# Interleaving the first two gate/up rounds of the feed-forward phase across the tensor, scalar and vector engines

A Trainium2 kernel in raw Bass, reviewed for correctness before it was run.

## The reference

~~~python
import jax, jax.numpy as jnp
from jax import lax
import numpy as np
D_MODEL = 1024
BATCH = 1
SEQ = 1024
DEPTH = 2
CHUNK = 64
HEAD_DIM = 64
N_MIXERS = 2
SWA_Q_HEADS = 16
SWA_KV_HEADS = 4
SWA_WINDOW = 128
SWA_WIN_CHUNKS = SWA_WINDOW // CHUNK
FOX_HEADS = 16
FOX_QBLOCK = 128
D_FF = -(-8 * D_MODEL // (3 * 256)) * 256
ROPE_THETA = 10000.0
RMS_EPS = 1e-6
NEG_INF = -1e30
N_A_LAYERS = (DEPTH + 1) // 2
N_B_LAYERS = DEPTH // 2
kernel_name = "hybrid_swa_sink_fox_trunk"
def _rmsnorm(x, g):
    xf = x.astype(jnp.float32)
    y = xf * lax.rsqrt(jnp.mean(xf * xf, axis=-1, keepdims=True) + RMS_EPS)
    return (y * g.astype(jnp.float32)).astype(x.dtype)
def _rope_tables(seq_len):
    half = HEAD_DIM // 2
    inv_freq = ROPE_THETA ** (-jnp.arange(half, dtype=jnp.float32) / half)
    ang = jnp.arange(seq_len, dtype=jnp.float32)[:, None] * inv_freq[None, :]
    return jnp.cos(ang), jnp.sin(ang)
def _rope(t, cos, sin):
    half = HEAD_DIM // 2
    tf = t.astype(jnp.float32)
    t1, t2 = tf[..., :half], tf[..., half:]
    c = cos[None, :, None, :]
    s = sin[None, :, None, :]
    return jnp.concatenate([t1 * c - t2 * s, t2 * c + t1 * s], axis=-1).astype(t.dtype)
def _chunk_band(t, n_back):
    pad = ((0, 0),) * (t.ndim - 2)
    parts = []
    for p in range(n_back, 0, -1):
        parts.append(jnp.pad(t, ((0, 0), (p, 0)) + pad)[:, :-p])
    parts.append(t)
    return jnp.concatenate(parts, axis=2)
def _swa_sink_mixer(h, w_in, sinks, w_out, cos, sin):
    B, S, _ = h.shape
    nc = S // CHUNK
    G = SWA_Q_HEADS // SWA_KV_HEADS
    n_back = SWA_WIN_CHUNKS - 1
    qkv = h @ w_in
    q, k, v = jnp.split(qkv, [SWA_Q_HEADS * HEAD_DIM, (SWA_Q_HEADS + SWA_KV_HEADS) * HEAD_DIM], axis=-1)
    q = _rope(q.reshape(B, S, SWA_Q_HEADS, HEAD_DIM), cos, sin)
    k = _rope(k.reshape(B, S, SWA_KV_HEADS, HEAD_DIM), cos, sin)
    v = v.reshape(B, S, SWA_KV_HEADS, HEAD_DIM)
    q = q.reshape(B, nc, CHUNK, SWA_KV_HEADS, G, HEAD_DIM)
    kb = _chunk_band(k.reshape(B, nc, CHUNK, SWA_KV_HEADS, HEAD_DIM), n_back)
    vb = _chunk_band(v.reshape(B, nc, CHUNK, SWA_KV_HEADS, HEAD_DIM), n_back)
    logits = jnp.einsum('bcqhgd,bckhd->bchgqk', q, kb,
                        preferred_element_type=jnp.float32) * (HEAD_DIM ** -0.5)
    back = n_back - jnp.arange(SWA_WIN_CHUNKS * CHUNK) // CHUNK
    valid = jnp.arange(nc)[:, None] >= back[None, :]
    logits = jnp.where(valid[None, :, None, None, None, :], logits, NEG_INF)
    sink = jnp.broadcast_to(sinks.astype(jnp.float32).reshape(1, 1, SWA_KV_HEADS, G, 1, 1),
                            logits.shape[:-1] + (1,))
    probs = jax.nn.softmax(jnp.concatenate([logits, sink], axis=-1), axis=-1)[..., :-1]
    o = jnp.einsum('bchgqk,bckhd->bcqhgd', probs.astype(vb.dtype), vb)
    return o.reshape(B, S, SWA_Q_HEADS * HEAD_DIM) @ w_out
def _fox_mixer(h, w_in, f_bias, w_out):
    B, S, _ = h.shape
    HD = FOX_HEADS * HEAD_DIM
    nq = S // FOX_QBLOCK
    proj = h @ w_in
    q, k, v, f_logit = jnp.split(proj, [HD, 2 * HD, 3 * HD], axis=-1)
    q = q.reshape(B, S, FOX_HEADS, HEAD_DIM)
    k = k.reshape(B, S, FOX_HEADS, HEAD_DIM)
    v = v.reshape(B, S, FOX_HEADS, HEAD_DIM)
    log_f = jax.nn.log_sigmoid(f_logit.astype(jnp.float32) + f_bias.astype(jnp.float32))
    cum = jnp.cumsum(log_f, axis=1)
    cum_k = cum.transpose(0, 2, 1)
    q_blocks = q.reshape(B, nq, FOX_QBLOCK, FOX_HEADS, HEAD_DIM).transpose(1, 0, 2, 3, 4)
    c_blocks = cum.reshape(B, nq, FOX_QBLOCK, FOX_HEADS).transpose(1, 0, 3, 2)
    k_pos = jnp.arange(S)
    scale = HEAD_DIM ** -0.5
    def block(args):
        qb, cb, i = args
        s = jnp.einsum('bqhd,bkhd->bhqk', qb, k, preferred_element_type=jnp.float32) * scale
        s = s + cb[..., None] - cum_k[:, :, None, :]
        q_pos = i * FOX_QBLOCK + jnp.arange(FOX_QBLOCK)
        s = jnp.where((k_pos[None, :] <= q_pos[:, None])[None, None], s, NEG_INF)
        p = jax.nn.softmax(s, axis=-1)
        return jnp.einsum('bhqk,bkhd->bqhd', p.astype(v.dtype), v)
    o = lax.map(block, (q_blocks, c_blocks, jnp.arange(nq)))
    o = o.transpose(1, 0, 2, 3, 4).reshape(B, S, HD)
    return o @ w_out
def _swiglu(h, w_gate_up, w_down):
    gu = h @ w_gate_up
    g, u = jnp.split(gu, 2, axis=-1)
    return (jax.nn.silu(g) * u) @ w_down
def setup_inputs(seed: int = 0) -> dict:
    key = jax.random.key(seed)
    ks = jax.random.split(key, 16)
    f32 = jnp.float32
    D = D_MODEL
    swa_in_w = (SWA_Q_HEADS + 2 * SWA_KV_HEADS) * HEAD_DIM
    fox_in_w = 3 * FOX_HEADS * HEAD_DIM + FOX_HEADS
    x = jax.random.normal(ks[0], (BATCH, SEQ, D), f32)
    norm_mix = 1.0 + 0.05 * jax.random.normal(ks[1], (DEPTH, D), f32)
    norm_ffn = 1.0 + 0.05 * jax.random.normal(ks[2], (DEPTH, D), f32)
    swa_w_in = jax.random.normal(ks[3], (N_A_LAYERS, D, swa_in_w), f32) * D ** -0.5
    swa_sinks = jax.random.normal(ks[4], (N_A_LAYERS, SWA_Q_HEADS), f32)
    swa_w_out = jax.random.normal(ks[5], (N_A_LAYERS, SWA_Q_HEADS * HEAD_DIM, D), f32) * (SWA_Q_HEADS * HEAD_DIM) ** -0.5
    fox_w_in = jax.random.normal(ks[6], (N_B_LAYERS, D, fox_in_w), f32) * D ** -0.5
    fox_f_bias = (jnp.linspace(1.0, 6.0, FOX_HEADS, dtype=f32)[None, :]
                  + 0.1 * jax.random.normal(ks[7], (N_B_LAYERS, FOX_HEADS), f32))
    fox_w_out = jax.random.normal(ks[8], (N_B_LAYERS, FOX_HEADS * HEAD_DIM, D), f32) * (FOX_HEADS * HEAD_DIM) ** -0.5
    ffn_w_gate_up = jax.random.normal(ks[9], (DEPTH, D, 2 * D_FF), f32) * D ** -0.5
    ffn_w_down = jax.random.normal(ks[10], (DEPTH, D_FF, D), f32) * D_FF ** -0.5
    norm_final = 1.0 + 0.05 * jax.random.normal(ks[11], (D,), f32)
    return {"x": x, "norm_mix": norm_mix, "norm_ffn": norm_ffn,
            "swa_w_in": swa_w_in, "swa_sinks": swa_sinks, "swa_w_out": swa_w_out,
            "fox_w_in": fox_w_in, "fox_f_bias": fox_f_bias, "fox_w_out": fox_w_out,
            "ffn_w_gate_up": ffn_w_gate_up, "ffn_w_down": ffn_w_down,
            "norm_final": norm_final}
def reference(x, norm_mix, norm_ffn, swa_w_in, swa_sinks, swa_w_out,
              fox_w_in, fox_f_bias, fox_w_out, ffn_w_gate_up, ffn_w_down, norm_final):
    cos, sin = _rope_tables(x.shape[1])
    for i in range(DEPTH):
        h = _rmsnorm(x, norm_mix[i])
        j = i // N_MIXERS
        if i % N_MIXERS == 0:
            mix = _swa_sink_mixer(h, swa_w_in[j], swa_sinks[j], swa_w_out[j], cos, sin)
        else:
            mix = _fox_mixer(h, fox_w_in[j], fox_f_bias[j], fox_w_out[j])
        x = x + mix.astype(x.dtype)
        h = _rmsnorm(x, norm_ffn[i])
        x = x + _swiglu(h, ffn_w_gate_up[i], ffn_w_down[i]).astype(x.dtype)
    return _rmsnorm(x, norm_final)
_drawn_inputs = setup_inputs
def setup_inputs(seed=0):
    import zlib
    import numpy as np
    out = dict(_drawn_inputs(seed))
    spreads = {}
    factors = {'swa_sinks': 8.0}
    for name, (base, spread) in spreads.items():
        noise = np.random.default_rng([zlib.crc32(name.encode()), seed]).standard_normal(out[name].shape)
        drawn = base * np.exp(spread * noise) if base else spread * noise
        out[name] = __import__('jax').numpy.asarray(drawn.astype(out[name].dtype))
    for name, factor in factors.items():
        out[name] = (out[name] * factor).astype(out[name].dtype)
    return out
~~~

## The kernel before

This version passed the check below.

Parts that the change does not touch are left out, as marked.

~~~python
import numpy as np
from contextlib import ExitStack
import concourse.bass as bass
from concourse import mybir
FP32 = mybir.dt.float32
F32R = mybir.dt.float32r
BF16 = mybir.dt.bfloat16
ALU = mybir.AluOpType
ACT = mybir.ActivationFunctionType
AX = mybir.AxisListType
P = 128
SEQ = 1024
D = 1024
KD = D // P
TT = SEQ // P
HALF = SEQ // 2
HD = 64
CHUNK = 64
SWA_Q, SWA_KV = 16, 4
GQ = SWA_Q // SWA_KV
FOX_H = 16
D_FF = 2816
FT = D_FF // P
DG = 2
DSTEPS = 7 * DG
DP = 4 * DSTEPS
D_REST = FT - KD * DG
KH = KD // 2
SWA_IN = (SWA_Q + 2 * SWA_KV) * HD // P
SWA_V = SWA_KV * HD // P
FOX_IN = 2 * FOX_H * HD // P
EPS = 1e-6
SCALE = HD ** -0.5
BIG = 1e30
def trunk(nc, x, norm_mix, norm_ffn, swa_w_in, swa_sinks, swa_w_out, fox_w_in, fox_f_bias, fox_w_out,
          w_gate_up, w_down, norm_final, rope, masks, out):
    ctx = ExitStack()
    with ctx:
# ... lines 39 to 91 left out
        B_AT = (188, 172, 156, 140, 108, 132, 92)
        B_LO = (196, 180, 164, 148, 116, 124, 100)
# ... lines 94 to 101 left out
        SET_AT = (124, 132, 116, 172, 140, 148)
# ... lines 103 to 146 left out
        psum = nc.alloc_psum_tensor("psum", [P, 8 * HALF], FP32)
        bank = [psum[:, i * HALF:(i + 1) * HALF] for i in range(8)]
        x_scr = nc.dram_tensor("x_scr", [P, KD, SEQ], FP32).ap()
        fox_qk = [nc.dram_tensor(f"fox_qk_{w}", [2 * FOX_H * HD, SEQ], FP32).ap() for w in ("hi", "lo")]
        fox_v = nc.dram_tensor("fox_v", [FOX_H // 2 * P, TT, P], FP32).ap()
        hid_scr = nc.dram_tensor("hid_scr", [P, FT, SEQ], FP32).ap()
        t_scr = nc.dram_tensor("t_scr", [P, KH * DG, 4 * HALF], FP32).ap()
        cum_scr = nc.dram_tensor("cum_scr", [FOX_H, SEQ], FP32).ap()
        def sem(name):
            return ctx.enter_context(nc.semaphore(name))
# ... lines 157 to 247 left out
        C_END = C_F1 + KD
# ... lines 249 to 251 left out
        NP = 7
        P_BANK = (0, 2, 1, 3, 0, 1, 3)
        S_OF = {2: 0, 3: 1, 4: 2, 5: 3}
        D_PAIRS = (3, 0, 1, 2)
        D_SET_TICK = (33, 35, 37, 45, 51, 52)
        D_W_TICK = (53, 54)
        D_CHAIN = (0, 1, 0, 1, 1, 0, 1)
        D_BEFORE = {2: 0, 3: 1, 4: 3, 5: 2, 6: 4}
        D_TO = ((0, 0), (0, 0), (1, 1), (0, 1), (1, 1), (0, 1), (1, 0))
        D_SUM = {2: 0, 3: 1, 4: 2, 5: 3}
        D_SLOT = (0, 1, 2, 3, 0, 1, 2, 3, 0, 1, 2, 3, 0, 2)
        NORM_SEQ = {(0, None): 0, (1, 0): 1, (1, 1): 2, (2, None): 3, (3, 0): 4, (3, 1): 5, (4, None): 6}
        SQ_USED = (0, 14, 30, 44, 60)
# ... lines 265 to 270 left out
        def norm_cols(part):
            t = norm_tiles(part)
            return slice(t[0], t[-1] + 1)
        def prod_at(r, i):
            return (prod_a, 2 * r + i + 1) if i < 2 else (prod_b, 5 * r + i - 1)
        def prod_bank(q, i):
            return bank[4 * q + P_BANK[i]]
        def a_block(q, i):
# ... lines 279 to 361 left out
        SWA_EARLY = 2
        T_BANKS = (4, 5, 7)
        O_BANK = 6
# ... lines 365 to 369 left out
        N_CONST = 7
        NEWTON_STEPS = 6
        GATE_STEPS = 16
        def a_step(a, pi, i, last):
# ... lines 374 to 379 left out
            return 2 * (pi + ahead) + i // a.steps, i // a.steps, i % a.steps
        def a_done(a, pi, i, first):
            if i == 0:
                return None if first else (pi - 1 if a.fox else 2 * pi - 1, 1, a.steps - 1)
# ... lines 384 to 430 left out
        def _(sp):
# ... lines 432 to 481 left out
            def load_a(layer, j, q):
                r = FT * layer + j
                wait(sp, a_low, NP * (r - 1))
                sp.dma_start(a_raw[q][:, 0, :, :], strip(gu_view[layer], j)).then_inc(a_loaded[q], 16)
                sp.dma_start(a_raw[q][:, 1, :, :], strip(gu_view[layer], FT + j)).then_inc(a_loaded[q], 16)
# ... lines 487 to 509 left out
            def load_down(layer, c0, stored_x):
# ... lines 511 to 519 left out
                def load_block(n):
# ... lines 521 to 527 left out
                    if (m := d_last_use(n)) is None:
                        sp.wait_ge(*prod_at(last, D_SLOT[n]))
                    else:
                        sp.wait_ge(d_prod, base + 4 * (m + 1))
# ... lines 532 to 536 left out
                def load_x(i):
                    sp.dma_start(x_t[:, 2 * i:2 * i + 2, :], x_scr[:, 2 * i:2 * i + 2, :]).then_inc(x_ffn[i], 16)
                sp.wait_ge(a_low, NP * last)
                for w in range(2):
                    load_even(0, w)
# ... lines 542 to 544 left out
                store_hid(layer, FT - 2, 0)
                sp.wait_ge(a_low, NP * (last + 1))
                for w in range(2, 4):
                    load_even(0, w)
                load_x(2)
                for n in range(4):
                    load_block(n)
                sp.wait_ge(*prod_at(last, 4))
                for w in range(4):
                    load_odd(0, w)
# ... lines 555 to 558 left out
                load_x(1)
                sp.wait_ge(*prod_at(last, 6))
                for w in range(4):
                    load_odd(1, w)
# ... lines 563 to 680 left out
        def _(pool):
# ... lines 682 to 709 left out
            def weight_sums(r, q):
# ... lines 711 to 713 left out
                for n, (dst, in0, in1, op) in enumerate(((0, a10, a11, ALU.add), (1, a00, a10, ALU.subtract),
                                                         (2, a_sum[0][:, :, :], a00, ALU.subtract),
                                                         (3, a01, a_sum[2][:, :, :], ALU.subtract))):
                    wait(pool, a_low, NP * (r - 1) + 3 + n)
                    wait(pool, a_summed, 4 * r + n)
                    nc.gpsimd.tensor_tensor(a_sum[dst][:, :, :], in0, in1, op).then_inc(a_summed, 1)
# ... lines 720 to 724 left out
            def down_sums(layer):
                base, last = DP * layer, FT * layer + FT - 1
                pool.wait_ge(a_low, NP * (last + 1))
                for g in range(DG):
                    for i in (2, 3, 4, 5):
                        for w in range(4):
# ... lines 731 to 741 left out
                            elif i == 4:
# ... lines 743 to 746 left out
                                else:
                                    pool.wait_ge(c_done, 4 * (last + 1))
                                dst, in0, in1, op = d_diff[w % 2][:, :, :], k_half(even, 0), k_half(odd, 0), ALU.subtract
                            else:
# ... lines 751 to 769 left out
            def sum_squares(g):
                def pair(i, first):
                    for p in range(2):
                        for h in range(2):
# ... lines 774 to 812 left out
        def _(act):
            def high(c, p):
# ... lines 815 to 818 left out
                wait(act, mm_done, 2 * c - 2)
                nc.scalar.activation(w_hi[p][:, :, :], w_raw[p][:, :, :], ACT.Copy).then_inc(w_high, 1)
            def d_high(c, p, n=D_REST):
                act.wait_ge(w_loaded[p], 8 * (c - p) + 16)
                wait(act, mm_done, 2 * c - 2)
                nc.scalar.activation(dw_hi[p][:, 0:n, :], dw_raw[p][:, 0:n, :], ACT.Copy).then_inc(w_high, 1)
            def norm_root(k, part=None):
                if k == 0:
# ... lines 827 to 832 left out
            def norm_spread(k, part=None):
                rstd = rstd_ffn if k % 2 else rstd_lin
                for h in range(2) if part is None else (part,):
                    act.wait_ge(bc_done, 2 * k + h + 1)
                    nc.scalar.activation(rstd[:, half(h)], bank[6 + h], ACT.Copy).then_inc(rstd_ready, 1)
            def part_high_of(p, before, scale, s, value):
                act.wait_ge(s, value)
                wait(act, stored[p], 16 * (before - p))
                nc.scalar.activation(part_hi[p][:, :], work_c[:, :], ACT.Copy, scale=scale).then_inc(part_high, 1)
            def value_copy(p, n, into, before=None):
                if before is not None:
                    act.wait_ge(stored[p], before)
                for h in range(2):
                    act.wait_ge(part_t, 2 * n + h + 1)
                    nc.scalar.activation(into[p][:, half(h)], bank[4 + h], ACT.Copy).then_inc(value_high, 1)
            def store_part(p, before, dst, m):
                act.wait_ge(part_low, before + 1)
                for t, d in ((part_hi, dst[0]), (part_lo, dst[1])):
                    act.dma_start(d[bass.ds(m * P, P), :], t[p][:, :].bitcast(FP32)).then_inc(stored[p], 16)
            def values_high(g):
                act.wait_ge(wv_in[g], 16)
                nc.scalar.activation(wv_hi[g][:, :, :], wv_raw[g][:, :, :], ACT.Copy).then_inc(wv_high, 1)
            def value_tile(n):
                g, t = n // TT, n % TT
# ... lines 857 to 880 left out
            def probs_high(a, u, e, s):
# ... lines 882 to 893 left out
                else:
                    nc.scalar.activation(swa_p[par][:, :], tb, ACT.Copy).then_inc(a.p_act, 1)
            def result_high(a, u, e, s):
                g = a.group(s)
                act.wait_ge(a.pv_done, a.groups * u + g + 1)
                if a.fox:
                    apart(act)
                    nc.scalar.activation(o_hi[g // 2][:, bass.ds(u, 1), g % 2 * 2 * P:(g % 2 + 1) * 2 * P],
                                         bank[O_BANK][:, 0:2 * P].unsqueeze(1), ACT.Copy).then_inc(a.oh_done, 1)
                else:
                    nc.scalar.activation(swa_out(o_hi, u, s), swa_result(), ACT.Copy).then_inc(a.oh_done, 1)
            def pair_act(a, pi, first, last):
                for i in range(2 * a.steps):
                    u, e, s = a_step(a, pi, i, last)
# ... lines 908 to 952 left out
            def update_ffn(c0, k, c_next=None):
                def pair(i, ahead):
                    for p in range(2):
                        c, m = c0 + 2 * i + p, 2 * i + p
                        for h in range(2):
                            act.wait_ge(evac_done, 2 * c + h + 1)
                            apart(act)
                            dst = (h_hi if c_next else x_fin)[:, bass.ds(m, 1), half(h)]
                            nc.scalar.activation(dst, x_t[:, bass.ds(m, 1), half(h)], ACT.Copy,
                                                 scale=gains[:, k + 1, bass.ds(m, 1)]).then_inc(hi_done, 1)
                            squares(m, k, h)
                        if c_next:
                            act.dma_start(x_scr[:, bass.ds(m, 1), :], x_t[:, bass.ds(m, 1), :]).then_inc(x_stored, 16)
                        if ahead:
                            d_high(c + 2, p)
                        elif c_next:
                            d_high(c_next + p, p, KD)
                with act.Fori(0, KD // 2 - 1) as i:
                    pair(i, True)
                pair(KD // 2 - 1, False)
            def weight_high(r, q, i):
                if i in S_OF:
                    act.wait_ge(a_summed, 4 * r + i - 1)
                elif i != 1:
                    act.wait_ge(a_loaded[q], 16 * (r - q) + 32)
                wait(act, *prod_at(r - 1, i))
                nc.scalar.activation(a_hi[i][:, :, :], a_block(q, i), ACT.Copy).then_inc(a_high, 1)
            def block_high(layer, i):
                src = (n00, n10, b_full[2], b_full[3], b_full[4], n11, b_full[6])[i]
                if i < 2 or i == 5:
                    act.wait_ge(n_done, 4 * layer + (1, 2, 0, 0, 0, 4)[i])
                if i >= 2:
                    act.wait_ge(t_dve, 4 * layer + (0, 0, 1, 2, 3, 4, 4)[i])
                nc.scalar.activation(b_hi[i][:, :, :], src[:, :, :], ACT.Copy).then_inc(b_high, 1)
            def set_part_high(layer, k):
                act.wait_ge(set_in[k], 16 * (layer + 1))
                nc.scalar.activation(set_hi[k][:, :], set_full[k][:, :], ACT.Copy).then_inc(set_high, 1)
            def down_weight_high(layer, c):
                g, i, w = d_split(c)
                if c >= NP:
                    act.wait_ge(d_prod, DP * layer + c - NP + 1)
                else:
                    act.wait_ge(*prod_at(FT * layer + FT - 1, c))
                if i in D_SUM:
                    act.wait_ge(d_summed, d_summed_at(layer, g, i, w))
                elif i == 6:
                    act.wait_ge(d_odd_in[g], 64 * (layer + 1))
                else:
                    act.wait_ge(d_even_in[w], 16 * (DG * layer + g + 1))
                nc.scalar.activation(a_hi[c % NP][:, :, :], d_operand(g, i, w), ACT.Copy).then_inc(d_ahigh, 1)
            def down_block_high(layer, n):
                act.wait_ge(d_block_in[n % 4], d_loads(layer, n))
                nc.scalar.activation(b_hi[D_SLOT[n]][:, :, :], d_full[D_SLOT[n]][:, :, :], ACT.Copy).then_inc(d_bhigh, 1)
            def down_act(layer, c0):
                for c in range(DP):
                    if c % 4 == 2 and c // 4 + 2 < DSTEPS:
                        down_block_high(layer, c // 4 + 2)
                    if c + NP < DP:
                        down_weight_high(layer, c + NP)
                    if c in D_SET_TICK:
                        set_part_high(layer, D_SET_TICK.index(c))
                    if c in D_W_TICK:
                        act.wait_ge(d_prod, DP * layer + 4 * 13)
                        d_high(c0 + D_W_TICK.index(c), D_W_TICK.index(c))
            def products_act(r, q, first=False, last=False, layer=0, c0=0):
                bk = lambda i: prod_bank(q, i)
                act.wait_ge(*prod_at(r, 0))
                wait(act, c_done, 4 * r - 3)
                nc.scalar.activation(p1_keep[:, :], bk(0), ACT.Copy).then_inc(p1_kept, 1)
                if not last and not first:
                    weight_high(r + 1, 1 - q, 0)
                    weight_high(r + 1, 1 - q, 1)
                act.wait_ge(c_done, 4 * r + 1)
                nc.scalar.activation(gate_out[q][:, half(0)], gate_out[q][:, half(0)], ACT.Silu).then_inc(silu_done, 1)
                act.wait_ge(*prod_at(r, 2))
                wait(act, p57_kept, r)
                nc.scalar.activation(p5_keep[:, :], bk(2), ACT.Copy).then_inc(p5_kept, 1)
                if not last:
                    weight_high(r + 1, 1 - q, 2)
                    weight_high(r + 1, 1 - q, 3)
                else:
                    down_weight_high(layer, 0)
                    down_block_high(layer, 0)
                    down_weight_high(layer, 1)
                    down_weight_high(layer, 2)
                act.wait_ge(*prod_at(r, 4))
                wait(act, c_done, 4 * r)
                nc.scalar.activation(u2_keep[:, :], bk(4), ACT.Copy).then_inc(u2_kept, 1)
                if not last:
                    weight_high(r + 1, 1 - q, 4)
                    weight_high(r + 1, 1 - q, 5)
                else:
                    down_block_high(layer, 1)
                    down_weight_high(layer, 3)
                    down_weight_high(layer, 4)
                act.wait_ge(c_done, 4 * r + 3)
                nc.scalar.activation(gate_out[q][:, half(1)], gate_out[q][:, half(1)], ACT.Silu).then_inc(silu_done, 1)
                if not last:
                    weight_high(r + 1, 1 - q, 6)
                else:
                    down_weight_high(layer, 5)
                    down_weight_high(layer, 6)
            def ffn(layer, c0, k):
                r0 = FT * layer
                norm_root(k, 1)
                for i in range(2):
                    weight_high(r0 + 1, 1, i)
                norm_spread(k, 1)
                for i in range(2, NP):
                    block_high(layer, i)
                products_act(r0, 0, True)
                products_act(r0 + 1, 1)
                with act.Fori(1, FT // 2 - 1) as i:
                    for q in range(2):
                        products_act(r0 + 2 * i + q, q)
                products_act(r0 + FT - 2, 0)
                products_act(r0 + FT - 1, 1, False, True, layer, c0)
                down_act(layer, c0)
            act.dma_start(gains[:, 0:1, :], norm_mix[0:1].rearrange("a (k p) -> p a k", p=P), allow_slow_non_contiguous=True).then_inc(gain_in, 16)
            for t in range(TT):
                ps, here = start_ps(t), (slice(None), slice(None), slice(t * P, (t + 1) * P))
                act.wait_ge(xin_t, t + 1)
                nc.scalar.activation(h_hi[here], ps, ACT.Copy)
                nc.scalar.activation(x_t[here], ps, ACT.Copy).then_inc(start_copy, 1)
                if t == 3:
                    high(0, 0)
            high(1, 1)
            act.wait_ge(start_copy, TT)
            act.dma_start(x_scr[:, :, :], x_t[:, :, :]).then_inc(x_stored, 16)
            norm_root(0)
            norm_spread(0)
            for c in range(SWA_IN - SWA_V):
                high(c + 2, c % 2)
            high(12, 0)
            nc.scalar.activation(warm[:, :], eps_c[:, :], ACT.Exp)
            own = [t[:, :, :].rearrange("p t d -> p (t d)") for t in swa_own]
            value_copy(0, 0, own)
# ... lines 1090 to 1098 left out
            act.wait_ge(gate_in, 32)
            nc.scalar.activation(wf_hi, wf_raw[:, :, :], ACT.Copy).then_inc(gate_w, 1)
            def fox_in_pair(i, scale, first=False):
                for p in range(2):
                    m = 2 * i + p
                    c = C_A1 + m
                    high(c + 2, p)
                    if not (first and p == 0):
                        store_part(1 - p, m - 1, fox_qk, m - 1)
                    part_high_of(p, m, scale, evac_done, 2 * c + 2)
# ... lines 1109 to 1139 left out
        def _(dve):
            V = nc.vector
# ... lines 1142 to 1237 left out
            def result_low(a, u, e, s):
# ... lines 1239 to 1244 left out
                else:
                    V.tensor_tensor(swa_out(o_lo, u, s), swa_result(), swa_out(o_hi, u, s).bitcast(FP32), ALU.subtract)\
                        .then_inc(a.o_free, 1)
            def pair_dve(a, pi, first, last):
                for i in range(2 * a.steps):
                    u, e, s = a_step(a, pi, i, last)
# ... lines 1251 to 1279 left out
            def update_out(c0, layer, back, k):
                for j in range(2 * KD):
# ... lines 1282 to 1299 left out
                    if j == KD + 5:
                        block_low(layer, 0, n00)
                    if j == KD + 6:
                        block_low(layer, 1, n10)
            def update_ffn(c0, c_next=None):
                def low_part(k):
# ... lines 1306 to 1310 left out
                for m in range(KD):
                    add_strip(c0 + m, m, m % 2)
                    if m < KD - 2 or c_next:
                        d_low(c0 + m + 2, m % 2, D_REST if m < KD - 2 else KD)
                    if c_next and m:
                        low_part(m - 1)
                if c_next:
                    low_part(KD - 1)
            def weight_low(r, q, i):
                dve.wait_ge(a_high, NP * r + i + 1)
                V.tensor_tensor(a_lo[i][:, :, :], a_block(q, i), a_hi[i][:, :, :].bitcast(FP32), ALU.subtract)\
                    .then_inc(a_low, 1)
            def block_low(layer, i, src):
                dve.wait_ge(b_high, NP * layer + i + 1)
                V.tensor_tensor(b_lo[i][:, :, :], src[:, :, :], b_hi[i][:, :, :].bitcast(FP32), ALU.subtract)\
                    .then_inc(b_low, 1)
            def normed(layer, k, dst, kh, h):
                for j in range(KH):
                    m = KH * kh + j
                    last = V.scalar_tensor_tensor(out=dst[:, j, :], in0=x_t[:, m, half(h)],
                                                  scalar=gains[:, k, m:m + 1], in1=rstd_ffn[:, half(h)],
                                                  op0=ALU.mult, op1=ALU.mult)
                last.then_inc(n_done, 1)
            def blocks_dve(layer, k):
                n0, t0 = 4 * layer, 4 * layer
                def mixed(dst, in0, in1):
                    V.tensor_tensor(dst[:, :, :], in0[:, :, :], in1[:, :, :], ALU.subtract).then_inc(t_dve, 1)
                dve.wait_ge(rstd_ready, 2 * k + 2)
                normed(layer, k, n01, 0, 1)
                dve.wait_ge(n_done, n0 + 3)
                mixed(b_full[2], n01, n00)
                dve.wait_ge(t_dve, t0 + 1)
                normed(layer, k, n11, 1, 1)
                block_low(layer, 2, b_full[2])
                dve.wait_ge(n_done, n0 + 4)
                mixed(b_full[3], n11, n01)
                mixed(b_full[4], n11, b_full[2])
                block_low(layer, 3, b_full[3])
                dve.wait_ge(t_dve, t0 + 3)
                mixed(b_full[6], n10, b_full[4])
                block_low(layer, 4, b_full[4])
                block_low(layer, 5, n11)
                block_low(layer, 6, b_full[6])
            def set_part_low(layer, k):
                dve.wait_ge(set_high, D_REST * layer + k + 1)
                V.tensor_tensor(set_lo[k][:, :], set_full[k][:, :], set_hi[k][:, :].bitcast(FP32), ALU.subtract)\
                    .then_inc(set_low, 1)
            def hidden_mixed(layer, r, i):
                n, (even, odd) = 4 * (KH * DG * layer + i), hid_out
                dve.wait_ge(hid_done, 2 * (r + 1))
                wait(dve, t_stored, 16 * (KH * DG * layer + i))
                V.tensor_tensor(t_out[:, 0, :], even[:, half(1)], even[:, half(0)], ALU.subtract).then_inc(t_made, 1)
                V.tensor_tensor(t_out[:, 1, :], odd[:, half(1)], even[:, half(1)], ALU.subtract).then_inc(t_made, 1)
                dve.wait_ge(t_made, n + 1)
                V.tensor_tensor(t_out[:, 2, :], odd[:, half(1)], t_out[:, 0, :], ALU.subtract).then_inc(t_made, 1)
                dve.wait_ge(t_made, n + 3)
                V.tensor_tensor(t_out[:, 3, :], odd[:, half(0)], t_out[:, 2, :], ALU.subtract).then_inc(t_made, 1)
                dve.wait_ge(t_made, n + 4)
            def down_weight_low(layer, c):
                g, i, w = d_split(c)
                dve.wait_ge(d_ahigh, DP * layer + c + 1)
                V.tensor_tensor(a_lo[c % NP][:, :, :], d_operand(g, i, w), a_hi[c % NP][:, :, :].bitcast(FP32), ALU.subtract)\
                    .then_inc(d_alow, 1)
            def down_block_low(layer, n):
                at0 = D_SLOT[n]
# ... lines 1376 to 1378 left out
            def down_dve(layer, c0):
                base = DP * layer
                for c in range(DP):
# ... lines 1382 to 1386 left out
                    dve.wait_ge(d_prod, base + c + 1)
                    wait(dve, d_add, base + c - 3)
                    V.tensor_tensor(x_t[:, m, half(h)], d_bank(c), x_t[:, m, half(h)], ALU.add).then_inc(d_add, 1)
                    if c % 4 == 2 and c // 4 + 2 < DSTEPS:
                        down_block_low(layer, c // 4 + 2)
                    if c + NP < DP:
                        down_weight_low(layer, c + NP)
                    if c in D_SET_TICK:
                        set_part_low(layer, D_SET_TICK.index(c))
                    if c in D_W_TICK:
                        d_low(c0 + D_W_TICK.index(c), D_W_TICK.index(c))
            def products_dve(r, j, q, first=False, last=False, layer=0, c0=0):
                bk = lambda i: prod_bank(q, i)
                gate_h = [gate_out[q][:, half(h)] for h in range(2)]
                hid_h = [hid_out[q][:, half(h)] for h in range(2)]
                if not last and not first:
                    weight_low(r + 1, 1 - q, 0)
                dve.wait_ge(*prod_at(r, 1))
                dve.wait_ge(p1_kept, r + 1)
                wait(dve, hid_done, 2 * (r - 1))
                V.tensor_tensor(gate_h[0], bk(1), p1_keep[:, :], ALU.add).then_inc(c_done, 1)
                if not last:
                    if not first:
                        weight_low(r + 1, 1 - q, 1)
                    weight_low(r + 1, 1 - q, 2)
                dve.wait_ge(*prod_at(r, 3))
                dve.wait_ge(p5_kept, r + 1)
                wait(dve, c_done, 4 * r - 2)
                V.tensor_tensor(p57_keep[:, :], bk(3), p5_keep[:, :], ALU.add).then_inc(p57_kept, 1)
                if not last:
                    weight_low(r + 1, 1 - q, 3)
                else:
                    down_weight_low(layer, 0)
                    down_block_low(layer, 0)
                    down_weight_low(layer, 1)
                    down_weight_low(layer, 2)
                dve.wait_ge(u2_kept, r + 1)
                dve.wait_ge(p57_kept, r + 1)
                wait(dve, hid_stored[q], 8 * (r - q))
                V.tensor_tensor(hid_h[1], u2_keep[:, :], p57_keep[:, :], ALU.add).then_inc(c_done, 1)
                if not last:
                    weight_low(r + 1, 1 - q, 4)
                else:
                    down_block_low(layer, 1)
                    down_weight_low(layer, 3)
                dve.wait_ge(*prod_at(r, 5))
                V.tensor_tensor(gate_h[1], bk(5), u2_keep[:, :], ALU.add).then_inc(c_done, 1)
                if not last:
                    weight_low(r + 1, 1 - q, 5)
                else:
                    down_weight_low(layer, 4)
                dve.wait_ge(silu_done, 2 * r + 2)
                dve.wait_ge(c_done, 4 * r + 3)
                V.tensor_tensor(hid_h[1], hid_h[1], gate_h[1], ALU.mult).then_inc(hid_done, 1)
                if last:
                    down_weight_low(layer, 5)
                dve.wait_ge(*prod_at(r, 6))
                V.tensor_tensor(hid_h[0], bk(6), u2_keep[:, :], ALU.add).then_inc(c_done, 1)
                if not last:
                    weight_low(r + 1, 1 - q, 6)
                dve.wait_ge(c_done, 4 * r + 4)
                V.tensor_tensor(hid_h[0], hid_h[0], gate_h[0], ALU.mult).then_inc(hid_done, 1)
                if last:
                    down_weight_low(layer, 6)
            def ffn(layer, c0, k, stored_x):
                r0 = FT * layer
                norm_diag(k, 1)
                for i in range(2):
                    weight_low(r0 + 1, 1, i)
                blocks_dve(layer, k)
                dve.wait_ge(x_stored, stored_x)
                products_dve(r0, 0, 0, True)
                products_dve(r0 + 1, 1, 1)
                hidden_mixed(layer, r0 + 1, 0)
                with dve.Fori(1, KH * DG) as i:
                    for q in range(2):
                        products_dve(r0 + 2 * i + q, 2 * i + q, q)
                    hidden_mixed(layer, r0 + 2 * i + 1, i)
                with dve.Fori(KH * DG, FT // 2 - 1) as i:
                    for q in range(2):
                        products_dve(r0 + 2 * i + q, 2 * i + q, q)
                products_dve(r0 + FT - 2, FT - 2, 0)
                products_dve(r0 + FT - 1, FT - 1, 1, False, True, layer, c0)
                down_dve(layer, c0)
            V.memset(eps_c[:, :], EPS)
            for t in range(TT):
                here = (slice(None), slice(None), slice(t * P, (t + 1) * P))
# ... lines 1474 to 1538 left out
            G = [g[:, :] for g in gate]
# ... lines 1540 to 1586 left out
        def _(pe):
            T = nc.tensor
# ... lines 1589 to 1642 left out
            def value_chunks(c0, pairs, freed, early=()):
                def pair(i, first):
                    for p in range(2):
                        c = c0 + 2 * i + p
# ... lines 1647 to 1660 left out
                values_t(c0 + 2 * pairs - 1, freed(2 * pairs - 1))
            def linear_rest(c0, pairs, n, mh, ml, first=1, w=(w_hi, w_lo)):
                with pe.Fori(first, pairs) as i:
                    for p in range(2):
# ... lines 1665 to 1768 left out
            def early_tiles(a):
                return KD - (1 if a.fox else 2)
            def pair_pe(a, pi, first, last, b=0):
                for i in range(2 * a.steps):
                    u, e, s = a_step(a, pi, i, last)
# ... lines 1774 to 1797 left out
            def out_projection(a, c0, k, layer):
# ... lines 1799 to 1803 left out
                for j in range(2, 2 * KD):
# ... lines 1805 to 1815 left out
                    if j == KD + 2:
                        norm_bc(k, 0)
            def product(r, q, i, blocks=None):
                pe.wait_ge(a_low, NP * r + i + 1)
                if blocks is not None:
                    pe.wait_ge(b_low, blocks + i + 1)
                if i == 4:
                    pe.wait_ge(p1_kept, r + 1)
                if i == 5:
                    pe.wait_ge(p5_kept, r + 1)
                if i == 6:
                    pe.wait_ge(p57_kept, r + 1)
                out_ps, more = prod_bank(q, i), i >= 4
                for j in range(KH):
                    T.matmul(out_ps, a_hi[i][:, j, :], b_hi[i][:, j, :], start=not more and j == 0, stop=False,
                             skip_group_check=True)
                    T.matmul(out_ps, a_hi[i][:, j, :], b_lo[i][:, j, :], start=False, stop=False,
                             skip_group_check=True)
                    last = T.matmul(out_ps, a_lo[i][:, j, :], b_hi[i][:, j, :], start=False, stop=j == KH - 1,
                                    skip_group_check=True)
                last.then_inc(prod_at(r, i)[0], 1)
            def products(r, q):
                wait(pe, c_done, 4 * (r - 1))
                for i in range(NP):
                    product(r, q, i)
            def ffn(layer, c0, k):
                r0, b0 = FT * layer, NP * layer
                pe.wait_ge(evac_done, 2 * (c0 - 1))
                product(r0, 0, 0, b0)
                norm_sums(k, 1)
                product(r0, 0, 1, b0)
                norm_bc(k, 1)
                for i in range(2):
                    product(r0 + 1, 1, i)
                for i in range(2, NP):
                    product(r0, 0, i, b0)
                for i in range(2, NP):
                    product(r0 + 1, 1, i)
                with pe.Fori(1, FT // 2) as i:
                    for q in range(2):
                        products(r0 + 2 * i + q, q)
                down_products(layer)
                def set_wait(h, k):
                    pe.wait_ge(set_low, D_REST * layer + k + 1)
                pe.wait_ge(d_add, DP * layer + 52)
                chunk(c0, 0, D_REST, set_hi, set_lo, set_wait, w=(dw_hi, dw_lo))
                chunk(c0 + 1, 1, D_REST, set_hi, set_lo, w=(dw_hi, dw_lo))
                linear_rest(c0, KD // 2, D_REST, set_hi, set_lo, w=(dw_hi, dw_lo))
            def down_products(layer):
                base, last = DP * layer, FT * layer + FT - 1
                for c in range(DP):
                    g, i, w = d_split(c)
                    n = 7 * g + i
                    if w == 0:
                        pe.wait_ge(d_blow, DSTEPS * layer + n + 1)
                    pe.wait_ge(d_alow, base + c + 1)
                    if i in D_BEFORE:
                        pe.wait_ge(d_add, base + 28 * g + 4 * D_BEFORE[i] + w + 1)
                    elif g:
                        pe.wait_ge(d_add, base + 28 * (g - 1) + 4 * (5 + i) + w + 1)
                    elif w == 0:
                        pe.wait_ge(c_done, 4 * (last + i))
                    at0, begin = D_SLOT[n], i < 3
                    for j in range(KH):
                        T.matmul(d_bank(c), a_hi[c % NP][:, j, :], b_hi[at0][:, j, :], start=begin and j == 0, stop=False,
                                 skip_group_check=True)
                        T.matmul(d_bank(c), a_hi[c % NP][:, j, :], b_lo[at0][:, j, :], start=False, stop=False,
                                 skip_group_check=True)
                        p_last = T.matmul(d_bank(c), a_lo[c % NP][:, j, :], b_hi[at0][:, j, :], start=False, stop=j == KH - 1,
                                          skip_group_check=True)
                    p_last.then_inc(d_prod, 1)
# ... lines 1887 to 1942 left out
_INS = ["x", "norm_mix", "norm_ffn", "swa_w_in", "swa_sinks", "swa_w_out", "fox_w_in", "fox_f_bias", "fox_w_out",
# ... lines 1944 to 1954 left out
def kernel(**inputs):
# ... lines 1956 to 1960 left out
    for name in _INS:
        a = np.ascontiguousarray(inputs[name])
        arrays[f"in_{name}"] = a
        args[name] = nc.dram_tensor(f"in_{name}", a.shape, mybir.dt.from_np(a.dtype), kind="ExternalInput").ap()
    for name, a in (("rope", rope), ("masks", masks)):
        arrays[f"in_{name}"] = a
        args[name] = nc.dram_tensor(f"in_{name}", a.shape, FP32, kind="ExternalInput").ap()
    out = nc.dram_tensor("out_0", (1, SEQ, D), FP32, kind="ExternalOutput").ap()
# ... lines 1969 to 1974 left out
~~~

## The change

At the start of each feed-forward layer the tensor engine waits while the normed blocks are mixed and split into high and low parts. The change fills that time by alternating the remaining products of round `r0` with those of round `r0 + 1`. To feed them, the weight splits 2 and 3 of the second round, and the copies of the first and third products of round `r0`, move up among the block splits. A small Silu activation on `warm` also brings the activation table in ahead of its first real use.

~~~diff
--- before.py
+++ after.py
@@ -1013,25 +1013,31 @@
                         set_part_high(layer, D_SET_TICK.index(c))
                     if c in D_W_TICK:
                         act.wait_ge(d_prod, DP * layer + 4 * 13)
                         d_high(c0 + D_W_TICK.index(c), D_W_TICK.index(c))
+            def keep_first(r, q):
+                act.wait_ge(*prod_at(r, 0))
+                wait(act, c_done, 4 * r - 3)
+                nc.scalar.activation(p1_keep[:, :], prod_bank(q, 0), ACT.Copy).then_inc(p1_kept, 1)
+            def keep_third(r, q):
+                act.wait_ge(*prod_at(r, 2))
+                wait(act, p57_kept, r)
+                nc.scalar.activation(p5_keep[:, :], prod_bank(q, 2), ACT.Copy).then_inc(p5_kept, 1)
             def products_act(r, q, first=False, last=False, layer=0, c0=0):
                 bk = lambda i: prod_bank(q, i)
-                act.wait_ge(*prod_at(r, 0))
-                wait(act, c_done, 4 * r - 3)
-                nc.scalar.activation(p1_keep[:, :], bk(0), ACT.Copy).then_inc(p1_kept, 1)
+                if not first:
+                    keep_first(r, q)
                 if not last and not first:
                     weight_high(r + 1, 1 - q, 0)
                     weight_high(r + 1, 1 - q, 1)
                 act.wait_ge(c_done, 4 * r + 1)
                 nc.scalar.activation(gate_out[q][:, half(0)], gate_out[q][:, half(0)], ACT.Silu).then_inc(silu_done, 1)
-                act.wait_ge(*prod_at(r, 2))
-                wait(act, p57_kept, r)
-                nc.scalar.activation(p5_keep[:, :], bk(2), ACT.Copy).then_inc(p5_kept, 1)
-                if not last:
+                if not first:
+                    keep_third(r, q)
+                if not last and not first:
                     weight_high(r + 1, 1 - q, 2)
                     weight_high(r + 1, 1 - q, 3)
-                else:
+                elif last:
                     down_weight_high(layer, 0)
                     down_block_high(layer, 0)
                     down_weight_high(layer, 1)
                     down_weight_high(layer, 2)
@@ -1057,10 +1063,18 @@
                 norm_root(k, 1)
                 for i in range(2):
                     weight_high(r0 + 1, 1, i)
                 norm_spread(k, 1)
-                for i in range(2, NP):
+                for i in (2, 3):
                     block_high(layer, i)
+                keep_first(r0, 0)
+                block_high(layer, 4)
+                nc.scalar.activation(warm[:, :], eps_c[:, :], ACT.Silu)
+                weight_high(r0 + 1, 1, 2)
+                keep_third(r0, 0)
+                block_high(layer, 5)
+                weight_high(r0 + 1, 1, 3)
+                block_high(layer, 6)
                 products_act(r0, 0, True)
                 products_act(r0 + 1, 1)
                 with act.Fori(1, FT // 2 - 1) as i:
                     for q in range(2):
@@ -1346,10 +1360,12 @@
                 mixed(b_full[3], n11, n01)
                 mixed(b_full[4], n11, b_full[2])
                 block_low(layer, 3, b_full[3])
                 dve.wait_ge(t_dve, t0 + 3)
+                weight_low(FT * layer + 1, 1, 2)
+                block_low(layer, 4, b_full[4])
                 mixed(b_full[6], n10, b_full[4])
-                block_low(layer, 4, b_full[4])
+                weight_low(FT * layer + 1, 1, 3)
                 block_low(layer, 5, n11)
                 block_low(layer, 6, b_full[6])
             def set_part_low(layer, k):
                 dve.wait_ge(set_high, D_REST * layer + k + 1)
@@ -1407,16 +1423,16 @@
                 V.tensor_tensor(gate_h[0], bk(1), p1_keep[:, :], ALU.add).then_inc(c_done, 1)
                 if not last:
                     if not first:
                         weight_low(r + 1, 1 - q, 1)
-                    weight_low(r + 1, 1 - q, 2)
+                        weight_low(r + 1, 1 - q, 2)
                 dve.wait_ge(*prod_at(r, 3))
                 dve.wait_ge(p5_kept, r + 1)
                 wait(dve, c_done, 4 * r - 2)
                 V.tensor_tensor(p57_keep[:, :], bk(3), p5_keep[:, :], ALU.add).then_inc(p57_kept, 1)
-                if not last:
+                if not last and not first:
                     weight_low(r + 1, 1 - q, 3)
-                else:
+                elif last:
                     down_weight_low(layer, 0)
                     down_block_low(layer, 0)
                     down_weight_low(layer, 1)
                     down_weight_low(layer, 2)
@@ -1846,12 +1862,13 @@
                 product(r0, 0, 1, b0)
                 norm_bc(k, 1)
                 for i in range(2):
                     product(r0 + 1, 1, i)
-                for i in range(2, NP):
+                product(r0, 0, 2, b0)
+                for i in range(3, NP):
                     product(r0, 0, i, b0)
-                for i in range(2, NP):
-                    product(r0 + 1, 1, i)
+                    product(r0 + 1, 1, i - 1)
+                product(r0 + 1, 1, NP - 1)
                 with pe.Fori(1, FT // 2) as i:
                     for q in range(2):
                         products(r0 + 2 * i + q, q)
                 down_products(layer)
~~~

## The check

The check is the build for the chip, then a run in the instruction-level simulator with its race detector on. The run must end, and the outputs must be finite and agree with the reference within bounds. The ways it can end:

A. it passes
B. a data race: two accesses to the same memory (SBUF, PSUM or DRAM) that nothing orders, a PSUM bank conflict among them
C. a semaphore race: a wait that different increments can meet, or an increment or clear that is not ordered with a wait and can change what the wait sees
D. deadlock or hang: instructions wait on each other for ever, whether the build finds the cycle, the simulator stops, or the run times out
E. NaN or inf turns up in an output or on the way
F. wrong values: finite, but they differ from the reference by more than the check allows
G. a read of memory that was never written or still holds another tile's data, or an access out of bounds
H. the build refuses the kernel: no space, an operand or instruction that the hardware rules do not allow, or a check of the builder such as low-precision accumulation
I. the chip stops the program with an error

## The review, before the run

**Order of the split counters (safe).** On ACT, `a_high` for `r0 + 1` rises in the order 0, 1, 2, 3 in `ffn`, then 4, 5, 6 in `products_act(r0, 0, True)`. DVE raises `a_low` in the same order: 0 and 1, then 2 and 3 in `blocks_dve`, then 4 to 6. The `not first` guards drop the duplicates. `b_high` and `b_low` still run 2 to 6.

**New waits inside `blocks_dve` (safe).** `weight_low(.., 2)` needs ACT's `weight_high(r0 + 1, 1, 2)`, which needs product (r0, 2). The last DVE step that product needs is `block_low` 2, which DVE has already issued. `weight_low(.., 3)` follows `mixed(b_full[6], ...)`, the fourth `t_dve` that `block_high(layer, 5)` waits for. No cycle there.

**Keep buffers and `warm` (safe).** `keep_first` and `keep_third` run once per round with their old guards. `warm` is scratch written by ACT.

**Banks 5 and 7 taken earlier by round `r0 + 1` (safe).** Both products wait for `a_low` values that follow `norm_root` and `norm_spread` on ACT and `rstd_ready` on DVE.

**Product semaphore `prod_b` (least trusted).** `prod_at` returns `(prod_b, 5 * r + i - 1)` for i ≥ 2. This assumes that all five late products of round r finish before any of round r + 1. `product` only adds one to the shared counter with `last.then_inc(prod_at(r, i)[0], 1)`. The old PE order kept the assumption; the new loop does not, and `prod_at` is unchanged. Counting from 5·r0:

- 1: (r0,2)
- 2: (r0,3)
- 3: (r0+1,2)
- 4: (r0,4)
- 5: (r0+1,3)
- 6: (r0,5)
- 7: (r0+1,4)
- 8: (r0,6)
- 9: (r0+1,5)
- 10: (r0+1,6)

The waits for products 2 and 3 of `r0` still match. The later ones do not:

- ACT copies `u2_keep` from bank 0 after `prod_at(r0, 4)`, count 3. That count is met by (r0+1,2), while (r0,4), which accumulates into bank 0, is the next increment. ACT's other waits, `c_done` at 4·r0 and 4·r0 + 1, do not imply count 4. PE's write and ACT's read of bank 0 are unordered.
- DVE reads bank 1 for `gate_h[1]` after count 4, but (r0,5) comes at 6.
- DVE reads bank 3 for `hid_h[0]` after count 5, but (r0,6) comes at 8. Product (r0,6) waits for `p57_kept`, an earlier DVE step, so nothing orders its write against this read.
- `weight_high(r0 + 1, 1, 4)`, 5 and 6 overwrite `a_hi[4..6]` after counts 3, 4 and 5, too early for the `r0` products still to read them. `weight_low` then rewrites `a_lo` under the same weak guard.

The Trainium skill's PSUM page says that a tensor-engine write and a scalar- or vector-engine read of one bank and quadrant must be kept apart by a semaphore, so the bank accesses alone are faults.

**Deadlock.** PE issues (r0+1,4) before (r0,6), and (r0+1,4) waits for `p1_kept` of round `r0 + 1`. ACT gives that only after `weight_high(r0 + 1, 1, 6)`, which is meant to wait for (r0,6). Correct counting would close a cycle here. The wait is only for count 5, which (r0+1,3) supplies, so ACT goes on and PE is released. The run therefore does not hang. Instead `a_hi[6]` already holds the next round's weights when (r0,6) reads it.

After ten increments the count is 5·r0 + 10, so the `Fori` rounds are back in step. The damage is in the first two rounds of each layer.

**Values.** `hid_h[0]` of round `r0` would most likely miss product 6, so the output would also be wrong. The race detector should speak during the run, before outputs are compared. All `prod_b` increments come from PE in program order, so this is unordered memory access rather than a semaphore race.

Chances: A 2%, B 85%, C 2%, D 4%, E 1%, F 4%, G 1%, H 0.5%, I 0.5%.

Forecast: B.

## The result

The version failed with a data race.

~~~text
RaceCondition: Single-core race (core 0)
READ(b_full4_193) without proper synchronization with prior op WRITE(b_lo4_188) which is DVE instruction #412, but this READ is only synchronized with DVE instructions through #409.
Prior Instruction I-5506 : DVE TensorTensor wait:S[b_high]>=5 out=[dt.float32r@b_lo4_188_set:[[2048, 128], [1, 2048]]] in=[dt.float32@b_full4_193_set:[[2048, 128], [1, 2048]], dt.float32@b_hi4_181_set:[[2048, 128], [1, 2048]]] op=AluOpType.subtract  update:S[b_low]++1
Current Instruction I-5507 : DVE TensorTensor out=[dt.float32@b_full6_195_set:[[2048, 128], [1, 2048]]] in=[dt.float32@n10_197_set:[[2048, 128], [1, 2048]], dt.float32@b_full4_193_set:[[2048, 128], [1, 2048]]] op=AluOpType.subtract  update:S[t_dve]++1
~~~

## The repair

A later version passed the same check. Against the failing version:

~~~diff
--- before.py
+++ after.py
@@ -266,19 +266,23 @@
             return bank[5] if k else start_ssq
         def start_ps(t):
             return psum[:, t % 4 * D:(t % 4 + 1) * D].rearrange("p (k q) -> p k q", q=P)
         def norm_tiles(part):
             return range(TT) if part is None else range(4 * part, 4 * part + 4)
         def norm_cols(part):
             t = norm_tiles(part)
             return slice(t[0], t[-1] + 1)
         def prod_at(r, i):
-            return (prod_a, 2 * r + i + 1) if i < 2 else (prod_b, 5 * r + i - 1)
+            if i < 2:
+                return prod_a, 2 * r + i + 1
+            if isinstance(r, int) and r >= 0 and r % FT < 2:
+                return prod_b, 5 * (r - r % FT) + ((1, 2, 4, 6, 8), (3, 5, 7, 9, 10))[r % FT][i - 2]
+            return prod_b, 5 * r + i - 1
         def prod_bank(q, i):
             return bank[4 * q + P_BANK[i]]
         def a_block(q, i):
             if i in S_OF:
                 return a_sum[S_OF[i]][:, :, :]
             strip, k0 = {0: (0, 0), 1: (0, KH), 6: (1, KH)}[i]
             return a_raw[q][:, strip, k0:k0 + KH, :]
         def d_split(c):
             return c // 28, c % 28 // 4, c % 4
@@ -1016,42 +1020,45 @@
                         d_high(c0 + D_W_TICK.index(c), D_W_TICK.index(c))
             def keep_first(r, q):
                 act.wait_ge(*prod_at(r, 0))
                 wait(act, c_done, 4 * r - 3)
                 nc.scalar.activation(p1_keep[:, :], prod_bank(q, 0), ACT.Copy).then_inc(p1_kept, 1)
             def keep_third(r, q):
                 act.wait_ge(*prod_at(r, 2))
                 wait(act, p57_kept, r)
                 nc.scalar.activation(p5_keep[:, :], prod_bank(q, 2), ACT.Copy).then_inc(p5_kept, 1)
-            def products_act(r, q, first=False, last=False, layer=0, c0=0):
+            def products_act(r, q, kept=False, first=False, last=False, layer=0, c0=0):
                 bk = lambda i: prod_bank(q, i)
-                if not first:
+                if not first and not kept:
                     keep_first(r, q)
                 if not last and not first:
                     weight_high(r + 1, 1 - q, 0)
                     weight_high(r + 1, 1 - q, 1)
                 act.wait_ge(c_done, 4 * r + 1)
                 nc.scalar.activation(gate_out[q][:, half(0)], gate_out[q][:, half(0)], ACT.Silu).then_inc(silu_done, 1)
-                if not first:
+                if not first and not kept:
                     keep_third(r, q)
                 if not last and not first:
                     weight_high(r + 1, 1 - q, 2)
                     weight_high(r + 1, 1 - q, 3)
                 elif last:
                     down_weight_high(layer, 0)
                     down_block_high(layer, 0)
                     down_weight_high(layer, 1)
                     down_weight_high(layer, 2)
                 act.wait_ge(*prod_at(r, 4))
                 wait(act, c_done, 4 * r)
                 nc.scalar.activation(u2_keep[:, :], bk(4), ACT.Copy).then_inc(u2_kept, 1)
                 if not last:
                     weight_high(r + 1, 1 - q, 4)
+                    if first:
+                        keep_first(r + 1, 1 - q)
+                        keep_third(r + 1, 1 - q)
                     weight_high(r + 1, 1 - q, 5)
                 else:
                     down_block_high(layer, 1)
                     down_weight_high(layer, 3)
                     down_weight_high(layer, 4)
                 act.wait_ge(c_done, 4 * r + 3)
                 nc.scalar.activation(gate_out[q][:, half(1)], gate_out[q][:, half(1)], ACT.Silu).then_inc(silu_done, 1)
                 if not last:
                     weight_high(r + 1, 1 - q, 6)
@@ -1068,25 +1075,25 @@
                     block_high(layer, i)
                 keep_first(r0, 0)
                 block_high(layer, 4)
                 nc.scalar.activation(warm[:, :], eps_c[:, :], ACT.Silu)
                 weight_high(r0 + 1, 1, 2)
                 keep_third(r0, 0)
                 block_high(layer, 5)
                 weight_high(r0 + 1, 1, 3)
                 block_high(layer, 6)
-                products_act(r0, 0, True)
-                products_act(r0 + 1, 1)
+                products_act(r0, 0, False, True)
+                products_act(r0 + 1, 1, True)
                 with act.Fori(1, FT // 2 - 1) as i:
                     for q in range(2):
                         products_act(r0 + 2 * i + q, q)
                 products_act(r0 + FT - 2, 0)
-                products_act(r0 + FT - 1, 1, False, True, layer, c0)
+                products_act(r0 + FT - 1, 1, False, False, True, layer, c0)
                 down_act(layer, c0)
             act.dma_start(gains[:, 0:1, :], norm_mix[0:1].rearrange("a (k p) -> p a k", p=P), allow_slow_non_contiguous=True).then_inc(gain_in, 16)
             for t in range(TT):
                 ps, here = start_ps(t), (slice(None), slice(None), slice(t * P, (t + 1) * P))
                 act.wait_ge(xin_t, t + 1)
                 nc.scalar.activation(h_hi[here], ps, ACT.Copy)
                 nc.scalar.activation(x_t[here], ps, ACT.Copy).then_inc(start_copy, 1)
                 if t == 3:
                     high(0, 0)
@@ -1355,21 +1362,21 @@
                 mixed(b_full[2], n01, n00)
                 dve.wait_ge(t_dve, t0 + 1)
                 normed(layer, k, n11, 1, 1)
                 block_low(layer, 2, b_full[2])
                 dve.wait_ge(n_done, n0 + 4)
                 mixed(b_full[3], n11, n01)
                 mixed(b_full[4], n11, b_full[2])
                 block_low(layer, 3, b_full[3])
                 dve.wait_ge(t_dve, t0 + 3)
+                mixed(b_full[6], n10, b_full[4])
                 weight_low(FT * layer + 1, 1, 2)
                 block_low(layer, 4, b_full[4])
-                mixed(b_full[6], n10, b_full[4])
                 weight_low(FT * layer + 1, 1, 3)
                 block_low(layer, 5, n11)
                 block_low(layer, 6, b_full[6])
             def set_part_low(layer, k):
                 dve.wait_ge(set_high, D_REST * layer + k + 1)
                 V.tensor_tensor(set_lo[k][:, :], set_full[k][:, :], set_hi[k][:, :].bitcast(FP32), ALU.subtract)\
                     .then_inc(set_low, 1)
             def hidden_mixed(layer, r, i):
                 n, (even, odd) = 4 * (KH * DG * layer + i), hid_out
~~~

## Which parts matter

Each of these was run through the same check:

- the repair without its part at lines 275 to 275 (from `return (prod_a, 2 * r + i + 1) if i < 2 else (prod_b, 5 * r + i - 1)`) of the failing version: failed with a data race ("PsumBankConflict: PSUM bank conflict (core 0): Activation READ(psum) and the earlier PE WRITE(psum) both use PSUM bank 0, partitions 0-31, and nothing orders them: the earlier instruction is PE instruction #1788 and engine Activation is only synchronized with PE instructions through #1776. Two engines may not access one 2048-byte PSUM bank within the same 32-partition quadrant at the same time, reads included and whether or not their bytes overlap (here partitions 0-127 on PE and 0-127 on Activation): the bank is one single-ported RAM per partition and t")
- the repair without its part at lines 1034 to 1034 (from `if not first:`) of the failing version: failed with a data race ("PsumBankConflict: PSUM bank conflict (core 0): Activation READ(psum) and the earlier PE WRITE(psum) both use PSUM bank 5, partitions 0-31, and nothing orders them: the earlier instruction is PE instruction #1848 and engine Activation is only synchronized with PE instructions through #1836. Two engines may not access one 2048-byte PSUM bank within the same 32-partition quadrant at the same time, reads included and whether or not their bytes overlap (here partitions 0-127 on PE and 0-127 on Activation): the bank is one single-ported RAM per partition and t")
- the repair without its part at lines 1049 to 1049 (from `weight_high(r + 1, 1 - q, 5)`) of the failing version: deadlocked ("DeadlockException: Deadlock detected! / simulate(): machine quiescent with 34 timeline(s) still parked — deadlock: /   core 0 I-10021: parked on DeviceAcquire { device: Engine { engine: PE, component: WAIT_STAGE }, role: OTHER, parts: DeviceParts { mask: 65535, mode: 0 } }")
- the repair without its part at lines 1077 to 1078 (from `products_act(r0, 0, True)`) of the failing version: failed with a data race ("RaceCondition: Single-core race (core 0) / READ(a_sum0_153) without proper synchronization with prior op WRITE(a_sum0_153) which is Pool instruction #83, but this READ is only synchronized with Pool instructions through #80. / Prior Instruction I-1332 :  PL TensorTensor wait:S[a_summed]>=R[Pool_tmp_1329] out=[dt.float32@a_sum0_153_set:[[512, 128], [1, 512]]] in=[dt.float32@a_raw0_151_set+1024:[[2048, 128], [1, 512]], dt.float32@a_raw0_151_set+1536:[[2048, 128], [1, 512]]] op=AluOpType.add  update:S[a_summed]++1")
- only the part of the repair at lines 275 to 275 (from `return (prod_a, 2 * r + i + 1) if i < 2 else (prod_b, 5 * r + i - 1)`) of the failing version: failed with a data race, as before
- only the part of the repair at lines 1025 to 1027 (from `def products_act(r, q, first=False, last=False, layer=0, c0=0):`) of the failing version: failed with a data race, as before

## Why

**The fault.** In `blocks_dve` the change puts `block_low(layer, 4, b_full[4])` before `mixed(b_full[6], n10, b_full[4])`. The version that passed had them the other way round.

`block_low` writes `b_lo[i]` from `src` minus `b_hi[i]`. The tool sets a write of `b_lo4_188` against a read of `b_full4_193`, so the two tensors share bytes. The allocation lines are left out, so whether they share every byte is not shown. The low part of block 4 is thus written over bytes of the full block. In the new order, `mixed` then reads `b_full[4]` after its last valid moment.

**The message.** I-5506 waits for `S[b_high]>=5`. With `NP * layer + i + 1` that is layer 0 and i = 4, so it is `block_low` 4. I-5507 writes `b_full6` from `n10` and `b_full4`, so it is `mixed(b_full[6], ...)`.

Counting back from DVE #412: #411 is `weight_low(FT * layer + 1, 1, 2)`, #410 is `block_low` 3 and #409 is `mixed(b_full[4], ...)`. That last one makes the third `t_dve` increment. The nearest wait is `dve.wait_ge(t_dve, t0 + 3)`, which covers exactly "through #409". The ACT copies that I-5506 and the `weight_low` wait for follow the same third increment, so they prove nothing later.

**The cure.** The repair moves `mixed(b_full[6], n10, b_full[4])` ahead of `weight_low` 2 and `block_low` 4. The read then comes before the overwrite, as in the old code. This cures the fault. A wait on `b_low` before `mixed` would probably quiet the detector, but `mixed` would still read overwritten data (not run).

No run isolates this move. The two runs of single parts lack it and failed "as before". The four runs that leave out one other part contain it, and each fails with a different message.

**A second fault behind the first.** The rest of the repair does not touch this message. It mends the `prod_b` count, which the interleaved PE order broke. Without the new `prod_at`, ACT reads bank 0 ordered only through PE #1776, while the write is #1788. The gap is 12 matmuls, one product of `KH` times three. The old count 5·r0 + 3 is met by (r0+1,2), and (r0,4), which writes bank 0, comes next.

The other parts follow from correct counting:

- PE issues (r0+1,4) before (r0,6), and (r0+1,4) waits for `p1_kept` of round r0 + 1. In the failing version ACT makes that copy only after `weight_high(r0 + 1, 1, 6)`. Once counted correctly, that split waits for (r0,6). This would be a cycle; the run with only the new `prod_at` ended in a data race, as before, so it does not show it. The repair moves `keep_first` and `keep_third` of round r0 + 1 up, before `weight_high` 5.
- Without that insertion, `kept` still skips the old `keep_first` call, so `p1_kept` never rises for the round; the run deadlocked.
- Without the guard at line 1034, `keep_third` runs twice for round r0 + 1. Its second read of bank 5 meets #1848. Counting 12 per product from #1776, that is (r0+1,5), which writes bank 5, and #1836 is (r0,6).
- Without the new calls at 1077 to 1078, `products_act(r0, 0, True)` binds `True` to `kept` instead of `first`, so the splits 0 to 3 are issued again. The `a_sum0` race belongs to that mixture of old calls and new signature; its exact path is not traced here.

**Not settled.** Which values the failing version would have produced, and whether its `prod_b` fault would have been the next report, is not run.

## On a chip

Yes: the code makes VectorE overwrite bytes of `b_full[4]` and then read them, so `b_full[6]`, the block for product 6, would be built at least partly from low parts, with possibly some stale columns, since the Trainium skill's page "VectorE: DVE Perf Modes" measures that an unguarded same-engine read-after-write can see old data. The wrong values rest on the code's order and the sharing that the tool message reveals; no chip run is shown. The `prod_b` fault behind it could also do harm, because the skill's PSUM page says that accesses by two engines to one bank and quadrant at the same time raise an error and can give wrong data.

## The review in hindsight

The letter B was right, but the review named another race than the one reported. The step that missed it is "New waits inside `blocks_dve` (safe)", which traced semaphores, closed with "No cycle there" and never looked at the data. The diff swaps `mixed(b_full[6], n10, b_full[4])` with `block_low(layer, 4, b_full[4])`. The review took the swap as harmless without asking whether `b_lo[4]` is stored over `b_full[4]`. The addresses of `b_full` are in lines left out, so the sharing could not be read off. The swap itself was in plain view, and it should have stayed an open suspicion.

The `prod_b` analysis was sound and concerns a real second fault. The run without the new `prod_at` gives the bank 0 conflict between ACT and PE that the review worked out. Its remark that correct counting would close a cycle through `p1_kept` fits the repair, which moves `keep_first` up, though the run with only the new `prod_at` ended in a data race, as before, and does not show the cycle.

## What to carry to other kernels

When a change swaps two instructions of one engine, check their bytes as well as their waits: a result may be stored over its own source, and then every other reader of that source must come first. An order that looks free by tensor names can be fixed by shared addresses. When products of two rounds are interleaved on one counting semaphore, recompute every wait value, then check that the corrected waits do not close a cycle. One report may hide another fault behind it, as the run without the new `prod_at` shows here.
